# A change to a kernel

A Trainium2 kernel in raw Bass. Each change is traced through the code before it is run; then its result is given, and at the end why.

## The inputs

From the reference program:

~~~python
D_MODEL = 1024
BATCH = 1
SEQ = 256
DEPTH = 2
CONV_WIDTH = D_MODEL
CONV_K = 3
POOL_WIDTH = D_MODEL
POOL_GROUPS = 4
POOL_WINDOWS = (2, 4, 8, 16)
N_HEADS = 16
N_KV_HEADS = 4
HEAD_DIM = D_MODEL // N_HEADS
WINDOW = 128
BLOCK = 128
N_BUCKETS = 32
MAX_DISTANCE = 128
N_BRANCHES = 3
D_FF = -(-8 * D_MODEL // (3 * 256)) * 256
EPS = 1e-6
NEG_INF = -1e30
Q_WIDTH = N_HEADS * HEAD_DIM
KV_WIDTH = N_KV_HEADS * HEAD_DIM
IN_SIZES = (CONV_WIDTH, CONV_WIDTH, CONV_WIDTH, POOL_WIDTH, Q_WIDTH, KV_WIDTH, KV_WIDTH,
            D_MODEL, D_MODEL, D_MODEL)
IN_TOTAL = sum(IN_SIZES)
DEPTH_2 = 1
HG_HEADS = 4
HG_HD = 128
HG_WIDTH = HG_HEADS * HG_HD
HG_CHUNK = 64
NSA_HEADS = 8
NSA_KV_HEADS = 2
NSA_HD = 64
NSA_GROUP = NSA_HEADS // NSA_KV_HEADS
NSA_WIDTH = NSA_HEADS * NSA_HD
NSA_KV_WIDTH = NSA_KV_HEADS * NSA_HD
N_BRANCH = 3
CMP_BLOCK = 32
CMP_STRIDE = 16
CMP_HIDDEN = 256
SLC_BLOCK = 64
SLC_TOPK = 16
SLC_Q_CHUNK = 64
WIN = 512
WIN_Q_BLOCK = 128
ROPE_DIM = NSA_HD // 4
def setup_inputs(seed=0):
    out = dict(first_inputs(seed))
    for name, value in second_inputs(seed + 1).items():
        if name != "x":
            out[name + "_2"] = value
    return out
def setup_inputs(seed=0):
    import zlib
    import numpy as np
    out = dict(_drawn_inputs(seed))
    spreads = {}
    factors = {'pool_scale': 4.122,
     'attn_sink': 27.697,
     'g_ffn': 2.9,
     'g_final': 2.683,
     'norm1_g_2': 6.708,
     'hg_norm_g_2': 21.408,
     'q_norm_g_2': 91.269,
     'k_norm_g_2': 29.9,
     'pe_cmp_2': 200.0,
     'norm2_g_2': 19.899,
     'conv_b_2': 20.029}
    for name, (base, spread) in spreads.items():
        noise = np.random.default_rng([zlib.crc32(name.encode()), seed]).standard_normal(out[name].shape)
        drawn = base * np.exp(spread * noise) if base else spread * noise
        out[name] = __import__('jax').numpy.asarray(drawn.astype(out[name].dtype))
    for name, factor in factors.items():
        out[name] = (out[name] * factor).astype(out[name].dtype)
    return out
~~~

## The kernel

This version passes the check below. Parts that the changes do not touch are left out, as marked.

~~~python
from contextlib import ExitStack
import math
import numpy as np
import concourse.bass as bass
from concourse import mybir
F32 = mybir.dt.float32
F32R = mybir.dt.float32r
I32 = mybir.dt.int32
ALU = mybir.AluOpType
ACT = mybir.ActivationFunctionType
AX = mybir.AxisListType
P = 128
T = 256
NT = T // P
D = 1024
# ... lines 16 to 21 left out
SKEW = 512
SHIFTS = 16
BIAS_HEADS = 4
FF = 2816
FJ = FF // T
HELD = 2
EPS = 1e-6
# ... lines 29 to 34 stand in the diff
PI_LOW = 3.1415925
HG = 4
H2 = 8
NCMP = (T - 32) // 16 + 1
UNITS2 = 3 * (H2 // 2)
LEVELS = [1, 2, 4, 8, 16, 32, 64]
PADW = 16
PW = T + 2 * PADW
LAYER_JOBS = (
    [("v", 0), ("k", 0)] + [("q", j) for j in range(4)] + [("kd", 0), ("kd", 1)]
# ... lines 45 to 49 left out
    + [("wo", j) for j in range(4)]
    + [(n, j) for j in range(FJ) for n in ("gate", "up")]
# ... lines 52 to 55 left out
DVE_JOBS = [x for x in LAYER_JOBS if x[0] in ("q", "kd", "x", "b", "wa", "wp", "wt", "gate", "up")]
# ... lines 57 to 63 left out
ADA_AT = {k: a for a, k in enumerate([JOB["gt", j] for j in range(4)] + list(range(JOB["gate", 1], NJOBS)))}
assert len(ADA_AT) == ADA_L
GATES = [("ga", j) for j in range(4)] + [("gp", j) for j in range(4)] + [("gt", j) for j in range(4)] \
    + [("gate", j) for j in range(FJ)]
# ... lines 68 to 74 left out
def layer_stream(l):
    ffn = ffn_order("gate", "up")[1:]
# ... lines 77 to 80 left out
    return [(l, *c) for c in (
# ... lines 82 to 87 left out
        + [("wo", 0), ("wo", 1), ("gate", 0), ("wo", 2), ("wo", 3)] + ffn[:cut])] \
# ... lines 89 to 99 left out
AHEAD = [(l, "gate", 0) for l in range(L)] + [(l, "v", 0) for l in range(1, L)] + [(L, "nq", 0), (L, "nq", 1), (L, "out", 3), (L, "fa", 0)]
IN_SLOTS = [x for x in STREAM if x not in UNSPLIT and x not in AHEAD]
# ... lines 102 to 114 left out
NQ, NK = H2, 6
# ... lines 116 to 131 left out
def kernel_body(nc, x_in, stream, ada, params, consts, masks, positions, rel_bias,
                      onehot, inv_count, sink, bias_rows, rows_in, c_in, norm_rows, out):
    with ExitStack() as ctx:
        def sb(name, shape, dt=F32):
            return ctx.enter_context(nc.sbuf_tensor(name, shape, dt))
        def sem(name):
            return ctx.enter_context(nc.semaphore(name))
# ... lines 139 to 169 left out
        arena = sb("arena", [P, ARENA])
# ... lines 171 to 177 left out
        def carver():
            at = [0]
            def carve(*dims):
# ... lines 181 to 186 left out
                elif len(dims) == 3:
                    a = a.rearrange("p (a b c) -> p a b c", a=dims[0], b=dims[1])
                elif len(dims) == 4:
# ... lines 190 to 200 left out
        stage = one(2, T)
        tmp = one(2, T)
# ... lines 203 to 273 left out
        gate_sum, up_sum = S1[:, 1], stage
# ... lines 275 to 279 left out
        beside = {"gate": feed.rearrange("p a k t -> p a (k t)"),
# ... lines 281 to 283 left out
        def split_of(x):
            if x == (L, "nq", 1):
                return v_beside[:, :, :]
            return beside[x[1]] if x in AHEAD else split[:, SLOT[x]]
        psum = ctx.enter_context(nc.psum_tensor("psum", [P, 8, 512], F32))
        bank = [psum[:, i, :] for i in range(8)]
# ... lines 290 to 325 left out
        bias_sb = sem("bias_sb")
# ... lines 327 to 358 left out
        dve_evac = sem("dve_evac")
        pm_ready = sem("pm_ready")
        merged_ready = sem("merged_ready")
        sig_ready = sem("sig_ready")
        act_ready = sem("act_ready")
        wh_ready = sem("wh_ready")
        wl_ready = sem("wl_ready")
        t_high = sem("t_high")
        yin_ready = sem("yin_ready")
        ao_split = sem("ao_split")
# ... lines 369 to 374 stand in the diff
        s_read = sem("s_read")
        negmax = sem("negmax")
        exp_done = sem("exp_done")
        p_ready = sem("p_ready")
        pt_done = sem("pt_done")
        pt_copied = sem("pt_copied")
        pv_done = sem("pv_done")
# ... lines 382 to 453 left out
        def dve_count(job):
            return DVE_JOBS.index(job) + 1
        def release(job, l):
            if job in ACT_JOBS:
                return act_evac, l * len(ACT_JOBS) + act_count(job)
            return dve_evac, l * len(DVE_JOBS) + dve_count(job)
# ... lines 460 to 475 left out
        def reader_of_gate(i, l):
            n, j = GATES[i]
            if n == "ga":
                return dve_evac, l * len(DVE_JOBS) + dve_count(("wa", j))
            if n == "gp":
                return dve_evac, l * len(DVE_JOBS) + dve_count(("wp", j))
            if n == "gt":
                return dve_evac, l * len(DVE_JOBS) + dve_count(("wt", j))
            return dve_evac, l * len(DVE_JOBS) + dve_count(("up", j))
# ... lines 485 to 490 stand in the diff
        @block.sync
        def _(sp):
            at_, w_ = CONSTS["ident"]
            n_ = L * 48
            assert PARAMS["layer"] == (0, n_) and at_ == 0
            sp.dma_start(x[:, 0, :], x_in[0:P, :]).then_inc(x_loaded[0], 16)
            sp.dma_start(cst[:, 0:w_], consts[:, 0:w_]).then_inc(first_tables, 16)
# ... lines 498 to 505 left out
            for dst, src in ((sinks[:, :], sink.partition_broadcast(P)),
                             (invc[:, :], inv_count.partition_broadcast(P))):
                sp.dma_start(dst, src).then_inc(small_loaded, 16)
            sp.dma_start(ring[:, 3, :], stream[3]).then_inc(w_loaded[3], 16)
            looped = AT[L, "c1v", 1] // RING * RING
            with sp.Fori(1, looped // RING) as it:
                for s in range(RING):
                    src = stream[it * RING + s]
                    sp.wait_ge(wl_ready, it * (2 * RING) + 2 * (s + 1 - RING))
                    sp.dma_start(ring[:, s, :], src).then_inc(w_loaded[s], 16)
# ... lines 516 to 526 left out
        def _(pool):
            pool.wait_ge(bias_sb, 1)
# ... lines 529 to 532 left out
            def bias_group(g):
                heads, row = slice(BIAS_HEADS * g, BIAS_HEADS * (g + 1)), SHIFTS * (SKEW + 1)
                for q0 in range(0, P, SHIFTS):
                    pool.dma_start(bias_t[q0:q0 + SHIFTS, heads], bass.AP(bias_dram.tensor, BIAS_HEADS * g * row + P - 1 - q0, [
                        [SKEW, SHIFTS], [row, BIAS_HEADS], [1, 3 * P]])).then_inc(bias_in[g], 16)
            bias_group(0)
            pool.wait_ge(job_done, JOB["kd", 0])
# ... lines 540 to 549 left out
            for dst, src in ((rows_sb[:, :], rows_in.partition_broadcast(P)), (pair_mask[:, :], masks)):
                pool.dma_start(dst, src).then_inc(block2_loaded, 16)
# ... lines 552 to 583 left out
        def _(pe):
# ... lines 585 to 631 left out
            def project_both(b, c, parts=(0, 1), ready={}):
                w = [chunk(c, T, part) for part in range(2)]
                for m in parts:
                    for k in range(KT):
                        if m == 0 and k % 4 == 0:
                            high_wait(c, k // 4)
                        if m == 0 and k in ready:
                            pe.wait_ge(*ready[k])
                        pe.matmul(bank[b + m].rearrange("p (a t) -> p a t", a=2), w[0][:, k, m * P:(m + 1) * P], h[:, :, k, :],
                                  start=k == 0, stop=False)
                for m in parts:
                    for k in range(KT):
                        if m == 0 and k % 4 == 0:
                            split_wait(c, k // 4)
                        mm = pe.matmul(bank[b + m][:, T:2 * T], w[1][:, k, m * P:(m + 1) * P], h[:, 0, k, :],
                                       start=False, stop=k == KT - 1)
                return mm
# ... lines 649 to 755 left out
            for l in range(L):
                def scores(i):
                    p, n = divmod(i, NT)
                    if i == 0:
                        pe.wait_ge(dve_evac, l * len(DVE_JOBS) + dve_count(("kd", 1)))
                    if i >= 1:
                        pe.wait_ge(s_read, l * UNITS1 + i)
                    for hh in range(2):
                        head = 2 * p + hh
                        q_ = (q_first if head < H1 // 2 else q_last)[:, head % (H1 // 2), n * P:(n + 1) * P]
                        for part in range(2):
                            mm = pe.matmul(bank[4 + hh][:, 0:T], q_, k_pair[:, part, p // 2, :],
# ... lines 768 to 791 left out
                for k, (name, j) in enumerate(LAYER_JOBS):
# ... lines 793 to 797 left out
                    if name == "wo" and j % 2 == 0:
                        pe.wait_ge(*release(("wt", j + 1), l))
                    elif name in ("gate", "up"):
                        if j >= 2 or (name, j) == ("up", 1):
                            pe.wait_ge(*release((name, j - 1), l))
                    elif k >= 4 and name != "wo" and LAYER_JOBS[k - 4][0] != "wo":
                        pe.wait_ge(*release(LAYER_JOBS[k - 4], l))
                    b = k % 4
                    if name == "kd":
# ... lines 807 to 809 left out
                    elif name in ("v", "k"):
                        mm = project_tokens(b, c, ready={(0, k_): (h_ready, k_ + 1) for k_ in range(KT)} if name == "v" else {})
                    elif name == "wa":
# ... lines 813 to 815 left out
                    elif name == "wp":
                        pe.wait_ge(pm_ready, l * 4 + j + 1)
                        mm = project(b, c, feed, at=2 * j, kts=2)
                    elif name == "wt":
# ... lines 820 to 822 left out
                    elif name == "wo" and j < 2:
                        mm = project_rows(c, h, j % 2, row_bank[0], pairs_of(merged_ready, l * 4))
                    elif name == "wo" and j == 2:
                        project_rows(c, h, 0, row_bank[1], parts=(0,))
                        project_rows((l, "wo", 3), h, 1, row_bank[1], parts=(0,)).then_inc(tile_done, 1)
                        mm = project_rows(c, h, 0, row_bank[1], parts=(1,))
                    elif name == "wo":
# ... lines 830 to 832 left out
                    elif (name, j) == ("gate", 0):
                        two_token_jobs(((l, ("gate", 0)), (l, ("up", 0))), (b, b + 1), 2 * l, (6, 7))
                        continue
                    elif (name, j) == ("up", 0):
                        continue
                    elif (name, j) == ("gate", 1):
                        project_both(FFN_BANK[name], c, (0,))
                        pe.wait_ge(tok_ready, l + 1)
                        turn_pairs(JOB["up", 0] % 4, lambda m, i: tmp[:, i, m * P:(m + 1) * P]).then_inc(tok_turned, 1)
# ... lines 842 to 847 stand in the diff
                    if name == "up" and j < FJ - HELD:
                        pe.wait_ge(act_ready, l * FJ + j)
                        down((l, "down", j - 1), j - 1).then_inc(down_used, 1)
                    if k in ATT_LAYER[l]:
                        i = ATT_LAYER[l][k]
                        if i >= 6 and i % 4 == 2:
                            values((i - 6) // 4)
# ... lines 855 to 882 left out
            def level(i):
# ... lines 884 to 890 left out
                for hd in range(HG):
                    for m in range(1 if last else 2):
                        tile = slice(m * P, (m + 1) * P)
                        if i == 0:
                            to, k_, q_ = bank[6 + hd // 2][:, (hd % 2 * 2 + m) * P:(hd % 2 * 2 + m + 1) * P], hk, hq[:, hd, tile]
                        else:
                            late = slice(hd * P, (hd + 1) * P) if last else slice((2 * hd + m) * P // 2, (2 * hd + m + 1) * P // 2)
                            to, k_, q_ = bank[6 + i % 2][:, late], hkh, hq_late[:, i % 2, late]
                        mm = pe.matmul(to, k_[:, hd, tile], q_, start=True, stop=True)
                mm.then_inc(level_done, 1)
            def rows(name, j, lhs, half, banks, ready={}, parts=(0, 1), ks=range(4)):
                if 0 in ks:
# ... lines 903 to 905 left out
                    elif (name, j) == ("hg", 0):
                        pe.wait_ge(*release2(("hi", 1)))
                    elif name == "out":
# ... lines 909 to 1166 left out
            for k, (name, j) in enumerate(BLOCK2_JOBS):
# ... lines 1168 to 1170 left out
                project_both(FFN_BANK[name], (L, name, j)).then_inc(job_done, 1)
# ... lines 1172 to 1186 left out
        def _(act):
            for dst, src in ((rel_bias_sb[0:32, :], rel_bias), (rel_bias_sb[32:33, :], bias_rows), (onehot_sb, onehot)):
                act.dma_start(dst, src).then_inc(bias_loaded, 16)
            def split_high(x, halves_=(0, 1)):
# ... lines 1191 to 1196 left out
                for half in halves_:
                    n = slice(half * CHUNK // 2, (half + 1) * CHUNK // 2)
                    act.copy(split_of(x)[:, 0, n], ring[:, AT[x] % RING, n]).then_inc(wh_ready, 1)
            def next_high(x, halves_=(0, 1)):
                if x in NEXT:
                    split_high(NEXT[x], halves_)
# ... lines 1203 to 1214 left out
            def norm_stats(k, order):
# ... lines 1216 to 1218 left out
                if k == 0:
                    act.wait_ge(bias_psum, 1)
                    act.activation(S1.rearrange("p u h s -> p (u h s)")[0:H1, 0:512], bank[4][0:H1, :], ACT.Copy,
                                   scale=HD ** 0.5).then_inc(bias_sb, 1)
                for i in range(NT):
                    deviation(k, i)
            def tile_high_(t, i, banks):
                for a in range(2):
                    act.wait_ge(tile_turned, 4 * t + 2 * i + a + 1)
                    act.copy(h[:, 0, 4 * a:4 * a + 4, i * P:(i + 1) * P], bank[banks[a]].rearrange("p (k t) -> p k t", k=4)) \
                        .then_inc(tile_high, 1)
            def high_part(n, b0, g, shift=None, kts=range(KT)):
                for kt in kts:
                    act.wait_ge(x_turned, KT * n + kt + 1)
                    src = bank[(b0 + kt) % 8][:, 0:T]
                    if shift is None:
                        act.activation(h[:, 0, kt, :], src, ACT.Copy, scale=g[:, kt:kt + 1]).then_inc(t_high, 1)
                    else:
                        if kt >= 2:
                            act.wait_ge(h_ready, KT * n + kt - 1)
                        act.activation(moved[:, kt % 2, :], src, ACT.Identity, bias=shift[:, kt:kt + 1],
# ... lines 1240 to 1249 left out
            for l in range(L):
                g_mix, g_ffn, _, _ = layer_params(l)
                if l == 0:
                    norm_stats(0, "rows")
                    act.wait_ge(first_loaded, 16)
                    act.copy(split_of((0, "v", 0))[:, 0, 0:CHUNK // 2], ring[:, 0, 0:CHUNK // 2]).then_inc(wh_ready, 1)
# ... lines 1256 to 1266 left out
                def copy_turned(i):
# ... lines 1268 to 1273 left out
                    act.copy((PT, PT_odd)[p % 2].rearrange("p h s t -> p (h s) t")[:, :, n * P:(n + 1) * P],
                             bank[6].rearrange("p (a b) -> p a b", a=4)).then_inc(pt_copied, 1)
                def copy_values(q):
                    act.wait_ge(pv_done, l * PAIRS1 + 2 * q + 2)
                    act.copy(ao_of(2 * q, 2), bank[7].rearrange("p (a t) -> p a t", a=2)).then_inc(ao_ready, 2)
                for k, (name, j) in enumerate(LAYER_JOBS):
                    if name == "gate" and 2 <= j <= FJ - HELD:
                        next_high((l, "down", j - 2))
                    src = halves(k % 4)
# ... lines 1283 to 1285 left out
                    if (l, name, j) == (0, "ga", 0):
                        act.wait_ge(tables_in, 32)
                        act.copy(w_ng[:, 0, :], prmc("w_ng")).then_inc(ng_high, 1)
                    if (name, j) in ACT_JOBS or name in ("q", "kd") or (name, j) == ("gate", 0):
                        act.wait_ge(job_done, l * NJOBS + k + 1)
                    elif name in ("gate", "up") and j >= 1:
                        act.wait_ge(job_done, l * NJOBS + k + 1)
                        act.wait_ge(act_ready, l * FJ + j)
                        act.copy(gate_sum if name == "gate" else up_sum, cross_part(FFN_BANK[name])).then_inc(cross_out, 1)
                        if name == "gate":
                            next_high((l, name, j))
                            act.wait_ge(*release((name, j), l))
                            src = gate_sum
                    if (name, j) in GATES:
                        i = GATES.index((name, j))
                        if i >= 4:
                            act.wait_ge(*reader_of_gate(i - 4, l))
# ... lines 1303 to 1311 stand in the diff
                            e = act.copy(k_twice[:, i], src[:, i, :].rearrange("p (h d) -> p h d", h=KV1).unsqueeze(2)
                                         .broadcast_to([P, KV1, 2, HD]))
                        e.then_inc(act_evac, 1)
                    elif name == "kd":
                        act.copy(k_pair[:, 0, 2 * j:2 * j + 2, :], src).then_inc(kd_high, 1)
                    elif name == "v":
                        act.copy(v1, src).then_inc(act_evac, 1)
                    elif name == "c":
                        if j >= 1:
                            act.wait_ge(dve_evac, l * len(DVE_JOBS) + dve_count(("x", j - 1)))
                        act.copy(stage, src).then_inc(act_evac, 1)
                    elif name == "u":
                        if j >= 1:
                            act.wait_ge(pm_ready, l * 4 + j)
                        act.copy(padded[:, :, PADW:PADW + T], src).then_inc(act_evac, 1)
                    if name == "wo" and j == 1:
                        load_sqrt()
                        next_high((l, "wo", 1))
                        square(2 * l + 1, "columns", 0)
                        square(2 * l + 1, "columns", 1)
                    if name == "wo" and j == 2:
                        square(2 * l + 1, "columns", 2)
                        deviation(2 * l + 1, 0)
                        next_high((l, "wo", 2))
                        tile_high_(2 * l, 0, (4, 5))
                        square(2 * l + 1, "columns", 3)
                        deviation(2 * l + 1, 1)
                        next_high((l, "wo", 3))
                        tile_high_(2 * l, 1, (6, 7))
# ... lines 1341 to 1347 stand in the diff
                    if (name, j) == ("gate", 5):
                        split_high((l + 1, "v" if l + 1 < L else "nq", 0))
                    if (l, name, j) == (L - 1, "gate", 6):
                        split_high((L, "nq", 1))
                    if k in ATT_LAYER[l]:
                        i = ATT_LAYER[l][k]
                        if i >= 6 and i % 4 == 2:
# ... lines 1355 to 1359 left out
                for j in range(FJ - 1 - HELD, FJ - 2):
                    next_high((l, "down", j))
                load_sqrt()
                if l + 1 < L:
# ... lines 1364 to 1366 left out
                    next_high((l, "down", FJ - 2))
# ... lines 1368 to 1371 left out
                    next_high((l, "down", FJ - 1))
# ... lines 1373 to 1388 left out
            next_high((L - 1, "down", FJ - 2), (0,))
# ... lines 1390 to 1394 left out
            next_high((L - 1, "down", FJ - 2), (1,))
            final_moved(1, 1)
            next_high((L - 1, "down", FJ - 1))
# ... lines 1398 to 1426 left out
            def hidden_copy(kv):
                act.wait_ge(cmp_used, kv + 1)
                act.copy(hid_rows[:, kv, :], bank[2 + kv][:, 0:T]).then_inc(hid_copied, 1)
# ... lines 1430 to 1434 left out
            def hgrn_high():
                act.wait_ge(ho_turned, 1)
                for i in range(2):
                    act.copy(feed[:, 0, 2 * i:2 * i + 2, :], halves(4 + i)).then_inc(hmix_high, 1)
# ... lines 1439 to 1447 left out
            def copy_turned2(u):
# ... lines 1449 to 1451 left out
                act.copy(PT2[u % 2], bank[2]).then_inc(pt2_copied, 1)
            def copy_mix(p):
                act.wait_ge(pv2_done, 6 * p + 6)
                act.copy(feed[:, 0, HG + 2 * p:HG + 2 * p + 2, :], halves(3)).then_inc(mix_high, 1)
# ... lines 1456 to 1463 left out
            def key_squares():
                job_wait("kk", 1)
                for i in range(NT):
                    act.activation(squares[:, i, NQ:NQ + NK, :], bank[2 + i][:, 0:NK * HD].rearrange("p (h d) -> p h d", d=HD),
                                   ACT.Square)
                    act.copy(vcr[:, i].rearrange("p g (a d) -> p g a d", a=2),
# ... lines 1470 to 1479 left out
            def keys_out():
                act.wait_ge(qk_turned, 2)
                for i in range(NT):
                    src, at = bank[2 + i].rearrange("p (a t) -> p a t", a=4), slice(i * P, (i + 1) * P)
                    act.activation(kcd[:, :, at], src[:, 0:2, :], ACT.Copy, scale=prmc("g_cols", 1, 1))
                    for br in range(2):
                        act.activation(ksw[:, br, at], src[:, 2 + br, :], ACT.Copy, scale=prmc("g_cols", 2 + br, 1))
                act.copy(vcd, bank[6].rearrange("p (i g t) -> p g i t", i=2, g=2)).then_inc(qk_ready, 1)
# ... lines 1488 to 1500 left out
            def values_out():
                job_wait("vv", 0)
                act.copy(vn, halves(5)).then_inc(act_evac, 1)
            def second_out():
                act.wait_ge(zeroed, 7)
                act.wait_ge(w2_done, 1)
                for g in range(2):
                    half, at = slice(g * HD, (g + 1) * HD), slice(g * NCMP, (g + 1) * NCMP)
                    act.copy(kcmp[half, at], bank[2][half, at])
                for i in range(4):
                    rows_ = slice(32 * i, 32 * i + 32)
                    e = act.copy(V4[rows_, i], bank[2][rows_, HD:3 * HD].rearrange("p (g d) -> p g d", g=2))
# ... lines 1513 to 1516 left out
            def hi_out():
                job_wait("hi", 1)
                for i in range(NT):
                    e = act.copy(hv[:, i, :], bank[4 + i])
                e.then_inc(act_evac, 1)
            def compressed_turned():
                act.wait_ge(cmp_turned, 1)
                act.copy(PcT, bank[2].rearrange("p (g t) -> p g t", g=2)).then_inc(cmp_copied, 1)
# ... lines 1525 to 1643 left out
            next_high((L, "out", 2), (0,))
            tile_moved(2 * L, 1, 0, (5, 7), gmod[:, 1, :], mod[:, 24:32])
            tile_moved(2 * L, 1, 1, (5, 7), gmod[:, 1, :], mod[:, 24:32])
            next_high((L, "out", 2), (1,))
            for k, (name, j) in enumerate(BLOCK2_JOBS):
                if name not in ("fa", "fv"):
                    continue
                if name == "fa" and 2 <= j <= FJ - HELD:
                    next_high((L, "down", j - 2))
# ... lines 1653 to 1656 left out
                act.copy(conv_sum[:, half], cross_part(FFN_BANK[name])).then_inc(conv_cross, 1)
                next_high((L, name, j))
# ... lines 1659 to 1669 left out
            for j in range(FJ - 1 - HELD, FJ):
                next_high((L, "down", j))
        @block.vector
        def _(dve):
# ... lines 1674 to 1678 left out
            def stt(out_, a, s, b, op0=ALU.mult, op1=ALU.add):
# ... lines 1680 to 1682 left out
            def low(out_, value, high):
                return dve.tensor_tensor(out_, value, high.bitcast(F32), ALU.subtract)
            def split_low(x, half_=None):
                for half in range(2) if half_ is None else (half_,):
                    n = slice(half * CHUNK // 2, (half + 1) * CHUNK // 2)
                    dve.wait_ge(wh_ready, AT[x] * 2 + half + 1)
                    low(split_of(x)[:, 1, n], ring[:, AT[x] % RING, n], split_of(x)[:, 0, n]).then_inc(wl_ready, 1)
            def next_low(x, half_=None):
                if x in NEXT:
                    split_low(NEXT[x], half_)
            def split_value(dst, at, value):
                link(dve.tensor_copy(dst[:, 0, at], value))
                return low(dst[:, 1, at], value, dst[:, 0, at])
# ... lines 1696 to 1700 left out
            def variance(k, order, i):
                dve.wait_ge(sq_ready, 4 * k + max(a for a in range(4) if QUARTERS[order][a][0] == i) + 1)
                dve.tensor_tensor(var[:, i:i + 1], sum_sq[:, i, 0:1], sum_sq[:, i, 1:2], ALU.add).then_inc(var_ready, 1)
# ... lines 1704 to 1721 left out
            def tile_low(t, i, a, banks):
                at = slice(i * P, (i + 1) * P)
                dve.wait_ge(tile_high, 4 * t + 2 * i + a + 1)
                low(h[:, 1, 4 * a:4 * a + 4, at], bank[banks[a]].rearrange("p (k t) -> p k t", k=4),
                    h[:, 0, 4 * a:4 * a + 4, at]).then_inc(tile_ready, 1)
            def gated(out_, turned, value):
                return stt(out_, turned, 1.0, value, ALU.add, ALU.mult)
# ... lines 1729 to 1742 left out
            for l in range(L):
# ... lines 1744 to 1754 left out
                def softmax_in(i):
# ... lines 1756 to 1767 left out
                    for hh in range(2):
                        ins = dve.tensor_tensor_reduce(
                            S1[:, u, hh, :], bank[4 + hh][:, 0:T], bias_t[:, 2 * p + hh, k0:k0 + T], -HD ** -0.5,
                            minus_sinks[:, l * H1 + 2 * p + hh:l * H1 + 2 * p + hh + 1], ALU.add, ALU.min, nm[:, u, hh:hh + 1])
                    ins.then_inc(s_read, 1)
                    dve.wait_ge(s_read, l * UNITS1 + i + 1)
                    dve.tensor_tensor(sm[:, u, :], sink_sb[:, 2 * p:2 * p + 2], nm[:, u, :], ALU.add).then_inc(negmax, 1)
                def softmax_out(i):
                    u = i % 2
                    dve.wait_ge(exp_done, l * UNITS1 + i + 1)
                    link(dve.tensor_tensor(rd[:, u, :], rs[:, u, :], es[:, u, :], ALU.add))
# ... lines 1779 to 1782 left out
                for k, (name, j) in enumerate(LAYER_JOBS):
                    if 1 <= ATT_LAYER[l].get(k, ATT_STEPS) <= UNITS1:
                        softmax_out(ATT_LAYER[l][k] - 1)
                    if name == "gate" and 2 <= j <= FJ - HELD:
                        next_low((l, "down", j - 2))
                    src = halves(k % 4)
                    pair = slice(2 * j, 2 * j + 2)
                    if (l, name, j) == (0, "x", 1):
                        dve.wait_ge(c_sig, 1)
                        stt(c_row, gain[:, :], 1.0, c_row, ALU.add, ALU.mult).then_inc(c_sig, 1)
                    if (l, name, j) == (0, "ga", 0):
                        dve.wait_ge(ng_high, 1)
                        low(w_ng[:, 1, :], prmc("w_ng"), w_ng[:, 0, :]).then_inc(ng_ready, 1)
                        dve.wait_ge(ng_ready, 1)
# ... lines 1797 to 1806 stand in the diff
                        low(k_pair[:, 1, pair, :], src, k_pair[:, 0, pair, :]).then_inc(dve_evac, 1)
                    if (name, j) == ("x", 0):
                        link(dve.memset(upad, 0.0))
                    if name == "x":
                        dve.wait_ge(act_evac, l * len(ACT_JOBS) + act_count(("c", j)))
                        dve.tensor_tensor(upad[:, :, 1:1 + T], src, stage, ALU.mult).then_inc(dve_evac, 1)
                        dve.wait_ge(dve_evac, l * len(DVE_JOBS) + dve_count(("x", j)))
                        for tap in range(3):
# ... lines 1815 to 1823 left out
                    elif name == "b":
                        if j >= 1:
                            dve.wait_ge(yin_ready, l * 4 + j)
                        dve.tensor_tensor(tmp, src, y1, ALU.mult).then_inc(dve_evac, 1)
                        dve.wait_ge(dve_evac, l * len(DVE_JOBS) + dve_count(("b", j)))
                        split_value(feed, pair, tmp).then_inc(yin_ready, 1)
                    elif name == "u":
# ... lines 1831 to 1834 left out
                        for d in range(j + 1):
                            nxt, width = sums[d % 2], width - 2 ** d
                            link(dve.tensor_tensor(nxt[:, :, 0:width], cur[:, :, 0:width],
                                                   cur[:, :, 2 ** d:2 ** d + width], ALU.add))
# ... lines 1839 to 1846 left out
                        link(stt(tmp, cur[:, :, at:at + T], 1.0 / 2 ** (j + 1), u_, op1=ALU.subtract))
                        for n, e in enumerate((slice(0, 8), slice(T - 8, T))):
                            ins = dve.tensor_tensor(tmp[:, :, e], edge[:, :, 8 * n:8 * n + 8], u_[:, :, e], ALU.subtract)
                        link(ins)
                        split_value(feed, pair, tmp).then_inc(pm_ready, 1)
                    elif name == "wa":
                        i = GATES.index(("ga", j))
                        dve.wait_ge(act_evac, l * len(ACT_JOBS) + act_count(("ga", j)))
                        gated(merged[:, pair, :], sig[:, i % 4], src).then_inc(dve_evac, 1)
                    elif name == "wp":
                        i = GATES.index(("gp", j))
                        dve.wait_ge(act_evac, l * len(ACT_JOBS) + act_count(("gp", j)))
                        gated(tmp, sig[:, i % 4], src).then_inc(dve_evac, 1)
                        dve.wait_ge(dve_evac, l * len(DVE_JOBS) + dve_count(("wp", j)))
                        for m in range(2):
                            row = merged[:, 2 * j + m, :]
                            ins = stt(row, tmp[:, m, :], p_scale[:, 2 * j + m:2 * j + m + 1], row)
                        link(ins)
                    elif name == "gt":
# ... lines 1866 to 1870 left out
                    elif name == "wt":
                        i = GATES.index(("gt", j))
                        dve.wait_ge(act_evac, l * len(ACT_JOBS) + act_count(("gt", j)))
                        gated(tmp, sig[:, i % 4], src).then_inc(dve_evac, 1)
                        dve.wait_ge(dve_evac, l * len(DVE_JOBS) + dve_count(("wt", j)))
                        link(dve.tensor_tensor(merged[:, pair, :], merged[:, pair, :], tmp, ALU.add))
                        split_value(h, pair, merged[:, pair, :]).then_inc(merged_ready, 1)
                    elif (name, j) == ("wo", 1):
                        for i in range(NT):
                            add_quarter((i, 0), row_bank[0][i], 0.5)
                    elif (name, j) == ("wo", 2):
                        nxt = (l, "wo", 2)
# ... lines 1883 to 1886 left out
                        next_low(nxt, 0)
                        tile_low(2 * l, 0, 0, (4, 5))
                        dve.wait_ge(job_done, l * NJOBS + JOB["wo", 3] + 1)
                        add_quarter((1, 1), row_bank[1][1], 0.5)
                        tile_low(2 * l, 0, 1, (4, 5))
                        next_low(nxt, 1)
                        variance(2 * l + 1, "columns", 1)
                        scaled_tile(2 * l + 1, 1)
                        next_low((l, "wo", 3), 0)
                        tile_low(2 * l, 1, 0, (6, 7))
                        tile_low(2 * l, 1, 1, (6, 7))
                        next_low((l, "wo", 3), 1)
                    elif (name, j) == ("gate", 0):
                        dve.wait_ge(sig_ready, l * FJ + j + 1)
                        i = GATES.index((name, j))
                        gated(tmp, sig[:, i % 4], src).then_inc(dve_evac, 1)
                    elif name == "gate":
                        b = FFN_BANK[name]
                        dve.wait_ge(cross_out, 2 * (l * (FJ - 1) + j) - 1)
                        dve.tensor_tensor(gate_sum, main_part(b), gate_sum, ALU.add).then_inc(dve_evac, 1)
                    elif name == "up":
                        dve.wait_ge(dve_evac, l * len(DVE_JOBS) + dve_count(("gate", j)))
                        if j == 0:
                            stt(tmp, tmp, 0.5, src, op1=ALU.mult).then_inc(tok_ready, 1)
                            dve.wait_ge(tok_turned, l + 1)
                            split_value(feed, slice(0, 2), src).then_inc(act_ready, 1)
                            dve.wait_ge(act_ready, l * FJ + 1)
                            dve.sem_inc(dve_evac, 1)
                        else:
                            i, b = GATES.index(("gate", j)), FFN_BANK[name]
                            dve.wait_ge(sig_ready, l * FJ + j + 1)
                            dve.wait_ge(act_ready, l * FJ + j)
                            link(gated(tmp, sig[:, i % 4], gate_sum))
                            dve.wait_ge(cross_out, 2 * (l * (FJ - 1) + j))
                            dve.tensor_tensor(up_sum, main_part(b), up_sum, ALU.add).then_inc(dve_evac, 1)
                            dve.wait_ge(dve_evac, l * len(DVE_JOBS) + dve_count(("up", j)))
                            link(stt(tmp, tmp, 0.5, up_sum, op1=ALU.mult))
                            if j >= FEED:
                                dve.wait_ge(down_used, l * FJ + j - FEED + 1)
                            at = 2 * (j % FEED)
                            split_value(feed, slice(at, at + 2), tmp).then_inc(act_ready, 1)
# ... lines 1928 to 1934 stand in the diff
                    if (name, j) == ("gate", 5):
                        split_low((l + 1, "v" if l + 1 < L else "nq", 0))
                    if (l, name, j) == (L - 1, "gate", 6):
                        split_low((L, "nq", 1))
                    if ATT_LAYER[l].get(k, ATT_STEPS) <= UNITS1:
                        i = ATT_LAYER[l][k]
                        if i < UNITS1:
# ... lines 1942 to 1948 left out
                for j in range(FJ - 1 - HELD, FJ - 2):
                    next_low((l, "down", j))
                dve.wait_ge(ada_summed, (l + 1) * ADA_L)
                link(dve.tensor_copy(mod[:, l * ADA_L:(l + 1) * ADA_L], mod_l[:, :]))
                if l + 1 < L:
# ... lines 1954 to 1959 left out
                    next_low((l, "down", FJ - 2), 0)
# ... lines 1961 to 1967 left out
                    next_low((l, "down", FJ - 2), 1)
                    tile_low(t, 1, 0, (6, 7))
                    tile_low(t, 1, 1, (6, 7))
                    next_low((l, "down", FJ - 1), 0)
                    next_low((l, "down", FJ - 1), 1)
            dve.tensor_tensor(mod[:, :], mod[:, :], prmc("b_ada"), ALU.add).then_inc(mod_ready, 1)
            dve.wait_ge(mod_ready, 1)
            for i, name in ((0, "norm1"), (1, "norm2")):
                link(stt(gmod[:, i, :], mod[:, 24 * i + 8:24 * i + 16], 1.0, prmc(name), op0=ALU.add, op1=ALU.mult))
# ... lines 1977 to 1984 left out
            def final_out(i):
                one_ = slice(i, i + 1)
                dve.wait_ge(sq_ready, 8 * L + 2 * i + 2)
                link(dve.tensor_tensor(var[:, one_], sum_sq[:, i, 0:1], sum_sq[:, i, 1:2], ALU.add))
                link(dve.tensor_scalar(var[:, one_], var[:, one_], 1.0 / D, EPS, ALU.mult, ALU.add))
                dve.reciprocal(dev[:, one_], var[:, one_]).then_inc(var_ready, 1)
                dve.wait_ge(sq2_ready, 2 * i + 2)
                link(dve.tensor_tensor(var2[:, one_], final[:, i, 0:1], final[:, i, 1:2], ALU.add))
# ... lines 1993 to 2007 left out
            def final_moved(i, a):
                dve.wait_ge(tile_turned, 4 * (2 * L - 1) + 2 * i + a + 1)
                for k in range(4):
                    kt = 4 * a + k
                    ins = dve.tensor_scalar(moved_tile[:, i, kt, :], bank[4 + 2 * i + a][:, k * P:(k + 1) * P],
                                            gmod[:, 0, kt:kt + 1], mod[:, kt:kt + 1], ALU.mult, ALU.add)
                link(ins)
            def tile_split(n, i, a):
# ... lines 2016 to 2020 left out
                low(h[:, 1, kts, at], value, h[:, 0, kts, at]).then_inc(kt_ready, 1)
# ... lines 2022 to 2034 left out
            next_low((L - 1, "down", FJ - 2))
            next_low((L - 1, "down", FJ - 1))
# ... lines 2037 to 2044 left out
            link(dve.tensor_scalar(turns, ang, 1.0 / (2 * math.pi), ROUND, ALU.mult, ALU.add))
# ... lines 2046 to 2057 left out
            link(dve.tensor_scalar(cosT, cosT, -2.0, 1.0, ALU.mult, ALU.add))
# ... lines 2059 to 2066 left out
            link(dve.tensor_tensor(lbs[:, 3, :], lbs[:, 1, :], lbs[:, 2, :], ALU.add))
# ... lines 2068 to 2071 left out
            def level_read_(i):
# ... lines 2073 to 2075 left out
                if i == 0:
                    ins = dve.copy_predicated(A_in.rearrange("p h m t -> p (h m) t"),
                                              pair_mask[:, 0:P].unsqueeze(1).broadcast_to([P, 2 * HG, P]),
                                              psum[:, 6:8, :].rearrange("p a (b t) -> p (a b) t", b=4))
                elif i < HG_STEPS - 1:
# ... lines 2081 to 2106 left out
            def running_sum(i):
# ... lines 2108 to 2110 left out
                dve.tensor_tensor(pairs[:, :, 1, :], pairs[:, :, 1, :], block_end, ALU.add).then_inc(hcum_ready, 1)
# ... lines 2112 to 2121 left out
            def scaled_queries():
                dve.wait_ge(qk_std, 1)
                link(dve.reciprocal(q_rec, q_std))
                link(dve.tensor_tensor(y[:, :, 0:NQ, :], psum[:, 0:NT, :].rearrange("p n (h d) -> p n h d", d=HD),
                                       q_rec.unsqueeze(3).broadcast_to([P, NT, NQ, HD]), ALU.mult))
            def scaled_keys():
# ... lines 2128 to 2133 left out
                link(dve.tensor_tensor(y[:, :, NQ + 4:NHEADS, :],
                                       psum[:, 2:2 + NT, 2 * HD:NK * HD].rearrange("p n (h d) -> p n h d", d=HD),
                                       k_rec[:, :, 2:NK].unsqueeze(3).broadcast_to([P, NT, 4, HD]), ALU.mult))
            def rope(at, count):
                heads = slice(at, at + count)
                for b in range(2):
                    ins = dve.tensor_tensor(crossed[:, :, heads, b, :], y[:, :, heads, 8 * (1 - b):8 * (2 - b)],
# ... lines 2141 to 2161 left out
            def hidden_value(kv):
# ... lines 2163 to 2167 left out
                for m in range(2):
                    src, gate = (a[:, m, :].rearrange("p (g n) -> p g n", g=2).unsqueeze(2).broadcast_to([P, 2, 4, NCMP])
# ... lines 2170 to 2172 left out
            def compressed_in():
                dve.wait_ge(cmp_scored, 1)
                src = bank[3][:, 0:NT * 8 * NCMP].rearrange("p (n j g c) -> p n g j c", n=NT, j=4, g=2)
# ... lines 2176 to 2221 left out
            def low_mix(p):
                dve.wait_ge(mix_high, p + 1)
                two_ = slice(HG + 2 * p, HG + 2 * p + 2)
                low(feed[:, 1, two_, :], halves(3), feed[:, 0, two_, :]).then_inc(mix_ready, 1)
            def query_sums():
                dve.wait_ge(q_sq, NT)
                dve.tensor_reduce(q_ss, squares[:, :, 0:NQ, :], AX.X, ALU.add).then_inc(q_sum, 1)
            def key_sums():
                dve.wait_ge(k_sq, NT)
                dve.tensor_reduce(k_ss, squares[:, :, NQ:NQ + NK, :], AX.X, ALU.add).then_inc(k_sum, 1)
# ... lines 2232 to 2265 left out
            def hg_low():
                for i in range(2):
                    dve.wait_ge(hmix_high, i + 1)
                    low(feed[:, 1, 2 * i:2 * i + 2, :], halves(4 + i), feed[:, 0, 2 * i:2 * i + 2, :]).then_inc(hmix_ready, 1)
# ... lines 2270 to 2272 left out
            def queries_out():
                dve.wait_ge(*release2(("hq", 1)))
                stt(hq, hqh, 1.0, hq, ALU.add, ALU.mult).then_inc(qh_ready, 1)
# ... lines 2276 to 2389 left out
            def out_in(i, a, ready):
# ... lines 2391 to 2393 left out
                dve.tensor_tensor(x_quarter(q), x_quarter(q), bank[b], ALU.add).then_inc(x_ready, 1)
# ... lines 2395 to 2419 left out
            for k, (name, j) in enumerate(BLOCK2_JOBS):
# ... lines 2421 to 2424 left out
                if name in ("fa", "fv"):
                    half, b = int(name == "fv"), FFN_BANK[name]
                    dve.wait_ge(conv_cross, 2 * j + half + 1)
                    dve.tensor_tensor(conv_sum[:, half], main_part(b), conv_sum[:, half], ALU.add).then_inc(pair_read, 1)
# ... lines 2429 to 2454 left out
            for i, q in enumerate(QUARTERS["rows"]):
# ... lines 2456 to 2458 left out
                dve.tensor_tensor(x_quarter(q), x_quarter(q), bank[4 + i], ALU.add).then_inc(out_ready, 1)
# ... lines 2460 to 2507 left out
def lay_out_stream(a):
# ... lines 2509 to 2530 left out
    heads = w_out[HG * P:].reshape(2, 4, HD, D).transpose(1, 0, 2, 3).reshape(H2 * HD, D)
# ... lines 2532 to 2572 left out
def lay_out_rows(a):
    heads = [a["q_norm_g_2"][0]] * NQ + [a["k_norm_g_2"][0, i] for i in (0, 0, 0, 0, 1, 1, 2, 2)]
# ... lines 2575 to 2594 left out
~~~

## The check

Each version is built for the chip and then run in the instruction-level simulator with its race detector on. The run must end, and the outputs must be finite and agree with the reference within bounds. A version can fail by a data race, a semaphore race, a deadlock, NaN or inf, wrong values, a read of memory that it has not written, or a refusal by the build. The simulator fills memory that was never written with NaN and refuses most reads of bytes that still belong to an earlier tile.

## Change 1, to the kernel above

~~~diff
--- before.py
+++ after.py
@@ -29,6 +29,7 @@
 NEG = -1e30
 CHUNK = 2048
 RING = 4
+Q_BANK = (2, 0, 6, 4)
 F_MIN = 2.0 ** -63
 ROUND = 1.5 * 2.0 ** 23
 TWO_PI = (6.28125, float(np.float32(1.934051513671875e-3)), 2 * math.pi - 6.28125 - 1.934051513671875e-3)
@@ -369,6 +370,8 @@
         ng_high = sem("ng_high")
         ng_ready = sem("ng_ready")
         down_used = sem("down_used")
+        q_cross = sem("q_cross")
+        q_joined = sem("q_joined")
         q_high = sem("q_high")
         kd_high = sem("kd_high")
         s_done = sem("s_done")
@@ -485,6 +488,8 @@
         FFN_BANK = {"gate": 2, "up": 0, "fa": 0, "fv": 2}
         def main_part(b):
             return psum[:, b:b + 2, 0:T]
+        def q_part(j, a):
+            return psum[:, Q_BANK[j]:Q_BANK[j] + 2, a * T:(a + 1) * T]
         def cross_part(b):
             return psum[:, b:b + 2, T:2 * T]
         block = ctx.enter_context(nc.Block())
@@ -842,6 +847,12 @@
                         mm = project_both(FFN_BANK[name], c, (1,))
                     elif name in ("gate", "up"):
                         mm = project_both(FFN_BANK[name], c)
+                    elif name == "q":
+                        if j == 1:
+                            pe.wait_ge(*release(("k", 0), l))
+                        if (l, j) == (0, 2):
+                            pe.wait_ge(bias_sb, 1)
+                        mm = project_both(Q_BANK[j], c)
                     else:
                         mm = project(b, c, h)
                     mm.then_inc(job_done, 1)
@@ -1303,9 +1314,14 @@
                         act.activation(sig[:, i % 4], src, ACT.Tanh, scale=0.5) \
                             .then_inc(sig_ready if name == "gate" else act_evac, 1)
                     elif name == "q":
+                        if j >= 1:
+                            act.wait_ge(q_joined, l * 4 + j)
+                        act.copy(stage, q_part(j, 1)).then_inc(q_cross, 1)
+                        next_high((l, name, j))
+                        act.wait_ge(q_joined, l * 4 + j + 1)
                         for odd in range(2):
                             q_, own, _, heads = q_heads(j, odd)
-                            e = act.copy(q_[own, heads, :], src[own])
+                            e = act.copy(q_[own, heads, :], tmp[own])
                         e.then_inc(q_high, 1)
                     elif name == "k":
                         for i in range(NT):
@@ -1341,7 +1357,7 @@
                     elif name == "wp":
                         if j == 3:
                             next_high((l, "wp", 0))
-                    elif (name, j) not in (("wo", 1), ("wo", 3)) and name not in ("gate", "kd") and (l, name, j) not in AHEAD:
+                    elif (name, j) not in (("wo", 1), ("wo", 3)) and name not in ("gate", "kd", "q") and (l, name, j) not in AHEAD:
                         next_high((l, name, j))
                     if (name, j) == ("wt", 3):
                         split_high((l, "gate", 0))
@@ -1797,10 +1813,13 @@
                     if name in ("x", "b", "wa", "wp", "wt") or (name, j) in (("wo", 1), ("up", 0)):
                         dve.wait_ge(job_done, l * NJOBS + k + 1)
                     if name == "q":
+                        dve.wait_ge(q_cross, l * 4 + j + 1)
+                        dve.tensor_tensor(tmp, q_part(j, 0), stage, ALU.add).then_inc(q_joined, 1)
+                        next_low((l, name, j))
                         dve.wait_ge(q_high, l * 4 + j + 1)
                         for odd in range(2):
                             q_, own, other, heads = q_heads(j, odd)
-                            ins = low(q_[other, heads, :], src[own], q_[own, heads, :])
+                            ins = low(q_[other, heads, :], tmp[own], q_[own, heads, :])
                         ins.then_inc(dve_evac, 1)
                     elif name == "kd":
                         dve.wait_ge(kd_high, l * 2 + j + 1)
@@ -1928,7 +1947,7 @@
                     if name == "wp":
                         if j == 3:
                             next_low((l, "wp", 0))
-                    elif (name, j) not in (("wo", 2), ("wo", 3), ("gate", 0)) and name != "kd" and (l, name, j) not in AHEAD:
+                    elif (name, j) not in (("wo", 2), ("wo", 3), ("gate", 0)) and name not in ("kd", "q") and (l, name, j) not in AHEAD:
                         next_low((l, name, j))
                     if (name, j) == ("wt", 3):
                         split_low((l, "gate", 0))
~~~

### Trace

1. Hunks in order.
 - `Q_BANK = (2, 0, 6, 4)`: first PSUM bank of each q job.
 - New semaphores `q_cross` and `q_joined`.
 - `q_part(j, a)`: banks `Q_BANK[j]` and the next, columns `a*T:(a+1)*T`.
 - PE: q jobs go from `project(b, c, h)` in bank k%4 to `project_both(Q_BANK[j], c)`, with waits for k's release at j=1 and for `bias_sb` at (0, 2).
 - ACT: q copies the cross part to `stage`, calls `next_high`, waits for `q_joined` and reads `tmp`.
 - ACT's tail `next_high` skips q.
 - DVE: q adds into `tmp`, calls `next_low`, waits for `q_high` and takes the low part from `tmp`.
 - DVE's tail `next_low` skips q.

2. Arithmetic. `project_both` writes `bank[b + m]` as two halves of 256 columns: high weight times `h[:, 0]` and high weight times `h[:, 1]`. Low weight times `h[:, 0]` is then added to columns T:2T. Main plus cross is the three-term split product. `start=k == 0` covers the whole 2 KiB bank, and later matmuls have `start=False`, so the bits set for columns T:2T let the second pass add. The output is 512 fp32, one bank. m=0 and m=1 lie in different banks, so neither start clears the other's bits. `q_part(j, 0)` is [128, 2, 256], like `stage` and `tmp` from `one(2, T)`. The operand shapes close.

3. Job indices: v=0, k=1, q0..q3=2..5, kd0=6, kd1=7. Banks: v 0, k 1, q0 2-3, q1 0-1, q2 6-7, q3 4-5, kd0 2, kd1 3.
 - q0 (k=2) has no release wait. Does anything still hold banks 2-3? In layer 0 the turned x sits in rotating banks `(b0 + kt) % 8`. v waits `(h_ready, k_ + 1)` for every k_. The exact DVE increment is in left-out lines, but v cannot read a complete `h` before both halves have been drawn from those banks.
 - In layer 1, gate's last reads of 2-3 precede the last `act_ready`, hence the last down product and the new `h`. v's input carries that order to q0.
 - q1 (k=3) overwrites banks 0-1, which v and k held. `pe.wait_ge(*release(("k", 0), l))` waits for ACT's k evacuation, and v's comes before it on ACT with its own `act_evac` increment. `k >= 4` gives no wait here, and this one is present.

4. q2 (k=4) gets `release(("v", 0))` from the generic branch and writes banks 6-7. In layer 1 the last users of 4-7 are the tile turns read by `tile_high_` and `tile_low(t, 1, ..., (6, 7))`. Those reads produce the `h` that v consumed. q3 (k=5) writes 4-5. In layer 0 bank 4 held the bias table read by ACT into `S1` with `bias_sb`. PE waits for `bias_sb` at q2, before q3. ACT issues that copy in `norm_stats(0, "rows")`, long before its first q job, so the wait cannot block for ever. Attention products in 4-7 from the previous layer precede its FFN.

5. Banks reused after q.
 - kd0 in bank 2 waits for q0's `dve_evac`. That increment follows `q_joined`, which follows the `stage` copy, so both bank readers are done.
 - kd1 in bank 3 waits for q1's evacuation, later still than q0's.
 - Job 8 in bank 0 waits for q2's evacuation, later than q1's. Job 9 in bank 1 waits for q3's.
 - `scores(0)` overwrites banks 4-5 only after `dve_evac` of kd1, past q3. Banks 6-7 are next written by attention after scores, also past q2.

6. Could ACT and DVE collide in a bank? ACT reads columns T:2T, then increments `q_cross`. DVE waits `q_cross >= l * 4 + j + 1` before reading columns 0:T of the same two banks. ACT itself began after `job_done`, so PE is finished. The next q job is in another bank pair. No overlap.

7. Handshake in layer 0, j=0: ACT writes `stage`, `q_cross`=1, `next_high`, waits `q_joined` 1. DVE waits `q_cross` 1, writes `tmp`, `q_joined`=1, `next_low`, waits `q_high` 1. ACT copies `tmp[own]` twice, `q_high`=1. DVE subtracts, `dve_evac` up. At j=1 ACT first waits `q_joined` 1, so `stage` is free. DVE overwrites `tmp` only after its earlier `q_high` wait, so ACT's two reads are done. Layer 1, j=3: `q_cross` 8, `q_joined` 8, `q_high` 8. Each semaphore has one incrementing engine.

8. DVE reads its own `tmp` in `low`. The Trainium skill's VectorE page says a same-engine read after write needs a semaphore. The wait on `q_high` follows ACT's wait on `q_joined`, incremented by the `tmp` write itself, so completion is carried. DVE's write of `tmp` for j+1 after its own reads in j is also behind in-order issue and the next `q_cross` wait.

9. Other holders of `stage` and `tmp`. In layer 1 `stage` was `up_sum`, last read by DVE's `stt(tmp, tmp, 0.5, up_sum, ...)` before the final `act_ready`, which down and the new `h` depend on. ACT's q0 waits on `job_done` after that. `tmp` in the last FFN was read by DVE only, and PE's `turn_pairs` read ended with `tok_turned`, which DVE waited for. Within the layer, "c" writes `stage` after ACT's `q_joined` wait for q3. "b" writes `tmp` after `q_high` for q3. Whether some setup buffer of layer 0 shares these bytes is in left-out lines.

10. Weight slots. `next_high` in q runs after the ACT wait on `job_done`, so PE has read the old halves. `split_low` waits `wh_ready` for the chunk, hence the same point. Both tails exclude q, so each q calls the pair once and `wh_ready`/`wl_ready` counts keep their order. ACT calls `next_high` before waiting `q_joined`, while DVE increments `q_joined` before `split_low` waits. The ring load waits on older `wl_ready` values, which DVE produced in earlier jobs. No cycle.

11. Legality. DVE's add has one PSUM input and one SBUF. `low` now has two SBUF inputs, `tmp[own]` and `q_[own]`, both starting at the same partition, so the different-quadrant hang case does not arise. Output at `other` is as before. ACT writes fp32 `stage` and reads SBUF `tmp`. Two more semaphores are added; the total is not visible.

12. Weighing: no printed fault. The riskiest access is q1's write of banks 0-1 without a generic wait, closed by `pe.wait_ge(*release(("k", 0), l))`. Next is q2/q3 in banks 4-7, closed by v's wait on complete `h` and by `bias_sb`. The residue is hidden aliasing and hidden users of banks 4-7. The forecast is a pass.

Verdict before the run: it passes the check (chance of passing: 88 in 100).

### Result

The version failed with a data race.

~~~text
RaceCondition: Single-core race (core 0)
WRITE(arena) without proper synchronization with prior op READ(arena) which is DVE instruction #32, but this WRITE is only synchronized with DVE instructions through #29.
Prior Instruction I-12362 : DVE TensorTensor wait:S[q_high]>=1 out=[dt.float32r@q_first_51_set+131072:[[2048, 64], [512, 2], [1, 256]]] in=[dt.float32@arena_set+14336:[[19656, 64], [1, 512]], dt.float32@q_first_51_set:[[2048, 64], [512, 2], [1, 256]]] op=AluOpType.subtract 
Current Instruction I-12365 : DVE TensorTensor wait:S[q_cross]>=2 out=[dt.float32@arena_set+14336:[[19656, 128], [1, 512]]] in=[dt.float32@psum_set:[[4096, 128], [512, 2], [1, 256]], dt.float32@arena_set+13824:[[19656, 128], [1, 512]]] op=AluOpType.add  update:S[q_joined]++1
~~~

## Trying a fix

The current instruction I-12365 is q1's `dve.tensor_tensor(tmp, q_part(j, 0), stage, ALU.add)`. Its output, arena offset 14336, is `tmp`. The prior one, I-12362, is the first of q0's two `low(q_[other, heads, :], tmp[own], q_[own, heads, :])`, which still reads it. From q0's add, the printed order is one add, likely two lows in `next_low`, then the two q lows: #29, #30, #31, #32, #33. `q_cross` at 2 carries only ACT's wait for `q_joined` at 1, so #29. ACT's `q_high` precedes the lows and cannot prove their reads finished. In-order issue is not completion. The change's add into the shared `tmp` set this off. A repair can make the add of each later q job wait for the preceding job's second low, whose `dve_evac` increment covers both reads. Waiting there on DVE needs no new semaphore and leaves ACT's handshake alone.

~~~diff
--- before.py
+++ after.py
@@ -1814,4 +1814,6 @@
                         dve.wait_ge(job_done, l * NJOBS + k + 1)
                     if name == "q":
+                        if j >= 1:
+                            dve.wait_ge(dve_evac, l * len(DVE_JOBS) + dve_count(("q", j - 1)))
                         dve.wait_ge(q_cross, l * 4 + j + 1)
                         dve.tensor_tensor(tmp, q_part(j, 0), stage, ALU.add).then_inc(q_joined, 1)
~~~

The awaited increment is issued by DVE before the wait, so it cannot deadlock, and its count comes from `DVE_JOBS`. It covers #32 and #33 before `tmp` is overwritten. At layer 1's q0, the last FFN reads arrive through `act_ready`, the down products and the new `h`; b's first write follows DVE's own `dve_evac` wait in x. No space or count changes. The remaining risk is a fault hidden behind this first race, in bank reuse or omitted aliases. Chance of passing: 87 in 100.

The patched version passed the check.

The run confirms that ordering each later q add behind the preceding q job's `dve_evac` increment removes the race, with no second fault; it was not run on a chip. The patch cures the fault. The forecast's remark on b and x rests partly on the left-out job order, and so is likely, not shown. The patch adds no wait at q0; that layer 1's q0 overwrites `tmp` safely also rests partly on left-out lines, those that make the new `h`.

## Why change 1 failed

The rule, borne out by the check's message and the passing run: to this check, a DVE write after DVE's own read, as here of `tmp`, needs an explicit drain between them or a semaphore path that starts at the completion of the read or of a later compute instruction on that engine. Before the change no such path was needed here, because q's low reads took PSUM `src` and q never wrote `tmp`.

Chip harm is not settled. The Trainium skill's VectorE page measures stale same-engine read after write, the opposite order of accesses.

The trace in hindsight. Step 8 went wrong: "DVE's write of `tmp` for j+1 after its own reads in j is also behind in-order issue and the next `q_cross` wait." It took issue order for completion, and never followed what `q_cross` carries. The increment that covers DVE's reads is `ins.then_inc(dve_evac, 1)`, which nothing on this path awaited until the patched version did.

Step 7 made the same omission: it closed the overwrite with "ACT's two reads are done" and left out DVE's two.

Step 9's reason for "b" is incomplete in the same way: `q_high` for q3 does not cover DVE's reads. The conclusion likely holds on DVE itself: in "x", DVE waits for `dve_evac` at `dve_count(("x", j))`, a count that includes q3's increment if "x" follows q3 in the partly left-out job list. Step 12 therefore found "no printed fault" where there was one, and ranked the wrong access as riskiest.

To carry over. When a change makes an engine reuse one scratch buffer across iterations, trace the semaphores awaited before the overwrite back to the instructions that increment them, through further waits where there are any. For each earlier read, on that same engine too, one of these paths must start at the completion of the read or of a later compute instruction or explicit drain on the reading engine; for the engine's own reads an explicit drain before the overwrite serves too.
